# A change to a kernel

A Trainium2 kernel in raw Bass. Each change is traced through the code before it is run; then its result is given, and at the end why.

## The inputs

From the reference program:

~~~python
D_MODEL = 1024
BATCH = 1
SEQ = 2048
DEPTH = 1
GRID_W = 64
CTX_LEN = 256
N_HEADS = 8
N_KV_HEADS = 2
HEAD_DIM = 64
WINDOW = 128
BLOCK = 128
ROPE_BASE = 10000.0
M_HEADS = 4
M_DIM = 128
CHUNK = 128
CONV_W = 3
ATT_WIDTH = N_HEADS * HEAD_DIM
KV_WIDTH = N_KV_HEADS * HEAD_DIM
M_WIDTH = M_HEADS * M_DIM
MIX_WIDTH = ATT_WIDTH + M_WIDTH
IN_SPLITS = (ATT_WIDTH, KV_WIDTH, KV_WIDTH, M_WIDTH, M_WIDTH, M_WIDTH, M_WIDTH, 4 * M_HEADS)
IN_COLS = sum(IN_SPLITS)
N_EXPERTS = 16
EXPERT_FF = 512
CAPACITY = 2
EPS = 1e-6
NEG = -1e30
f32 = jnp.float32
D_MIX = D_MODEL
ATTN_HEADS = 4
QK_NOPE_DIM = 128
QK_ROPE_DIM = 64
QK_HEAD_DIM = QK_NOPE_DIM + QK_ROPE_DIM
V_HEAD_DIM = 128
ATTN_WIDTH = ATTN_HEADS * V_HEAD_DIM
Q_LORA_RANK = 256
KV_LORA_RANK = 128
ROPE_THETA = 10000.0
Q_BLOCK = 128
LRU_WIDTH = D_MIX - ATTN_WIDTH
LRU_HEADS = 4
LRU_BLOCK = LRU_WIDTH // LRU_HEADS
CONV_WIDTH = 4
LRU_C = 8.0
IN_PROJ_WIDTH = Q_LORA_RANK + KV_LORA_RANK + QK_ROPE_DIM + 2 * LRU_WIDTH
def setup_inputs(seed=0):
    out = dict(first_inputs(seed))
    for name, value in second_inputs(seed + 1).items():
        if name != "x":
            out[name + "_2"] = value
    return out
def setup_inputs(seed=0):
    import zlib
    import numpy as np
    out = dict(_drawn_inputs(seed))
    spreads = {}
    factors = {'norm1_w': 5.118,
     'norm2_w': 6.051,
     'q_norm_w': 8.0,
     'k_norm_w': 8.0,
     'sink': 8.0,
     'mlstm_norm_w': 5.51,
     'norm1_g_2': 3.895,
     'q_a_norm_2': 8.0,
     'kv_a_norm_2': 11.626,
     'q_norm_2': 8.0,
     'k_norm_2': 8.0,
     'lru_ba_2': 64.0,
     'lru_bx_2': 48.728,
     'attn_out_norm_2': 31.2,
     'lru_out_norm_2': 28.024,
     'b_router_group_2': 38.792,
     'b_router_expert_2': 45.272,
     'conv_b_2': 8.0,
     'norm2_g_2': 8.0}
    for name, (base, spread) in spreads.items():
        noise = np.random.default_rng([zlib.crc32(name.encode()), seed]).standard_normal(out[name].shape)
        drawn = base * np.exp(spread * noise) if base else spread * noise
        out[name] = __import__('jax').numpy.asarray(drawn.astype(out[name].dtype))
    for name, factor in factors.items():
        out[name] = (out[name] * factor).astype(out[name].dtype)
    return out
~~~

## The kernel

This version passes the check below. Parts that the changes do not touch are left out, as marked.

~~~python
from contextlib import ExitStack
import concourse.bass as bass
import numpy as np
from concourse import mybir
F32 = mybir.dt.float32
BF16 = mybir.dt.bfloat16
I32 = mybir.dt.int32
U32 = mybir.dt.uint32
ALU = mybir.AluOpType
ACT = mybir.ActivationFunctionType
AX = mybir.AxisListType.X
P = 128
D = 1024
# ... lines 14 to 38 left out
class Chain:
    def __init__(self, engine, sem, turn=0, per=0, first=0):
        self.engine, self.sem, self.base, self.n = engine, sem, turn * per + first, 0
# ... lines 42 to 59 left out
    def ps(self, name, shape, dt=F32):
# ... lines 61 to 66 left out
def constants(nc, K):
    K["ident"] = nc.alloc_sbuf_tensor("ident", [P, P], F32)
    K["ones"] = nc.alloc_sbuf_tensor("ones", [P, P], F32)
# ... lines 70 to 73 left out
    with nc.Block() as block:
        @block.gpsimd
        def _(pool):
            for n in ("ones", "tri_le", "tri_ge", "ident"):
# ... lines 78 to 82 left out
            pool.affine_select(out=K["tri_le"][:, :], in_=K["tri_le"][:, :], compare_op=ALU.is_ge, fill=0.0,
                               base=0, pattern=[[1, P]], channel_multiplier=-1).then_inc(cut, 1)
# ... lines 85 to 90 stand in the diff
    TURNS = M // BANK // ACROSS
    QUAD = P // ACROSS
# ... lines 93 to 96 left out
class SecondModulation:
# ... lines 98 to 113 left out
        self.K, self.vector, self.b_ada, self.norms, self.rows_out, self.banks = K, vector, b_ada, norms, rows_out, banks
# ... lines 115 to 125 left out
    def load_small(self, sp):
        sp.wait_ge(self.cleared, 1)
        sp.dma_start(self.c[:, :, 0], self.vector, allow_slow_non_contiguous=True).then_inc(self.small_in, 16)
        Q = Modulation.QUAD
# ... lines 130 to 138 left out
    def product(self, pe, n):
        Q = Modulation.QUAD
# ... lines 141 to 153 left out
    def turn(self, pe):
        pe.wait_ge(self.added, Modulation.TURNS)
        for g in range(Modulation.TURNS):
            for q in range(BANK // P):
                mm = pe.transpose(self.banks[g][:, q * P:(q + 1) * P], self.row[:, g, q * P:(q + 1) * P], self.K["ident"][:, :])
        mm.then_inc(self.turned, 1)
    def finish(self, dve):
        dve.wait_ge(self.turned, 1)
        A = Modulation.ACROSS
# ... lines 163 to 170 left out
    def put(self, sp):
        sp.wait_ge(self.added, Modulation.TURNS)
        A, Q = Modulation.ACROSS, Modulation.QUAD
# ... lines 174 to 195 left out
def first_modulation(nc, K, results, c, vectors, w_mod, b_mod, norm1, first_weights):
    A, Q = Modulation.ACROSS, Modulation.QUAD
    NV = len(vectors)
    cols, scale1 = results[0], results[1]
    with Stage(nc, "mod1") as s:
# ... lines 201 to 204 left out
        ps = s.ps("ps", [P, BANK])
        psT = s.ps("psT", [P, BANK])
# ... lines 207 to 246 left out
        def _(dve):
# ... lines 248 to 251 left out
            for v in range(NV):
                dve.tensor_copy(cols[:, 0:16, v].rearrange("p (j q) -> p j q", j=A),
                                psT[:, :].rearrange("p (q j r) -> p j q r", q=BANK // P, j=A)[:, :, :, v]).then_inc(copied, 1)
# ... lines 255 to 259 left out
class EarlyColumns:
    def __init__(self, nc, stack, name, w_in, n_fm):
        self.w = stack.enter_context(nc.sbuf_tensor(name, [P, KD, w_in.shape[1]], F32))
        self.view, self.first = w_in.rearrange("(k p) n -> p k n", p=P), w_in.shape[1] - n_fm
        self.fm_landed, self.tm_landed = nc.alloc_semaphore(f"{name}_fm_landed"), nc.alloc_semaphore(f"{name}_tm_landed")
    def load_rows(self, sp, part):
        k = slice(*((0, 4), (4, 6), (6, 8))[part])
        sp.dma_start(self.w[:, k, self.first:], self.view[:, k, self.first:]).then_inc(self.fm_landed, 16)
        sp.dma_start(self.w[:, k, 0:self.first], self.view[:, k, 0:self.first]).then_inc(self.tm_landed, 16)
# ... lines 269 to 273 left out
        self.A, self.Q = Modulation.ACROSS, Modulation.QUAD
# ... lines 275 to 313 left out
    def turn(self, pe, K, banks):
        pe.wait_ge(self.added, self.PARTS * KD)
        for r in range(self.PARTS):
            for q in range(BANK // P):
                mm = pe.transpose(banks[r][:, q * P:(q + 1) * P], self.row[:, r, q * P:(q + 1) * P], K["ident"][:, :])
        mm.then_inc(self.turned, 1)
# ... lines 320 to 335 left out
def first_projection(nc, K, groups, first_weights, late_mod, rope, q_norm, k_norm, taps, tm_out, qT_out, kT_out, conv_out, tm_k,
                     gate_rows, b_gates):
    TB, G, D2 = 2, 256, M_DIM
    w, x, x_landed = first_weights.w, first_weights.x, first_weights.x_landed
    n_cols, fm_lo, tm_chunks = w.shape[2], 768, TM1
    H, W, KEEP = HEADS + KV_HEADS, ATT_W + KV_W, ATT_W + 128
    NF, NC = FM_COLS // P, len(tm_chunks)
    NT = TB * NC
    U, NB = NF + NT, 3
    total = sum(g[1] for g in groups)
# ... lines 346 to 348 left out
    L = G + 2
# ... lines 350 to 380 left out
    with Stage(nc, "inp1") as s:
# ... lines 382 to 400 left out
        psT = s.ps("psT", [P, 4, BANK])
        psU = s.ps("psU", [P, NB, BANK])
        psX = s.ps("psX", [P, BANK])
# ... lines 404 to 441 left out
        def wait_taken(engine, g, step):
# ... lines 443 to 446 left out
            else:
                engine.wait_ge(tm_kept, g * NT + kept_order.index(step) + 1)
        def late(g, by=1):
            return not isinstance(g, int) or g >= by
# ... lines 451 to 467 left out
        first = (0, 0, 0, groups[0][0], *groups[0][2:])
        @block.sync
        def _(sp):
            def load(g, par, i, xs, A, B):
                for j in range(TB):
                    if late(g):
                        sp.wait_ge(turned, g * TB * 2 - TB * 2 + 2 * (j + 1))
                    sp.dma_start(x[:, j, :], xs[bass.ds(i * G + j * P, P), :]).then_inc(x_landed[j], 16)
# ... lines 476 to 499 left out
        def _(dve):
# ... lines 501 to 511 left out
            def rotate(b, par):
                dve.wait_ge(tm_kept, b * NT + NT)
# ... lines 514 to 547 left out
            def rotate_keys(b, par):
                c = slice(ATT_W, W)
                dve.wait_ge(tm_kept, b * NT + NC + 2)
# ... lines 551 to 615 left out
            def make_right(g, pair, n):
                at_g = g * 8 - 8 + right_order.index((pair, n))
                to = rights[pair]
# ... lines 619 to 633 left out
            def keep_step(g, step):
                wait_made(dve, g, step)
                dve.tensor_copy(tm[:, step[0], tm_at[3]:tm_at[3] + 272], step_bank(step)).then_inc(tm_kept, 1)
# ... lines 637 to 640 left out
            def fast_body(g, par, following):
# ... lines 642 to 649 left out
                dve.wait_ge(fm_kept, g * NF + NF)
# ... lines 651 to 677 left out
                dve.wait_ge(tm_kept, g * NT + kept_order.index((P3, SLIM)) + 1)
# ... lines 679 to 686 left out
                dve.wait_ge(tm_kept, g * NT + NT)
                keep_gates(g, 1)
            def body(g, par, following):
# ... lines 690 to 694 left out
                if late(g):
                    rotate(g - 1, 1 - par)
                    dve.tensor_copy(t3_gates, gates_quadrant[:, :, :]).then_inc(quadrant_saved, 1)
                    dve.wait_ge(fm_kept, g * NF + NF)
# ... lines 699 to 703 left out
                for j in range(TB):
                    if late(g):
                        dve.wait_ge(tm_stored[j], g * 16)
                    for c, lo, n, at, by in chunks_of(g):
                        u = NF + j * NC + c
                        dve.wait_ge(unit, units_before(g) + u + 1)
                        dve.tensor_copy(tm[:, j, at:at + n], psU[:, u % NB, 0:n]).then_inc(tm_kept, by)
# ... lines 711 to 719 left out
                    dve.wait_ge(tm_kept, g * NT + (j + 1) * NC)
# ... lines 721 to 733 left out
            dve.wait_ge(gated, 2 * TB * total)
# ... lines 735 to 745 left out
        def _(act):
# ... lines 747 to 764 left out
            def q_keep(b):
                if late(b):
                    act.wait_ge(q_stored, b * 48)
                for j in range(TB):
                    act.wait_ge(q_turned, b * 3 + (j + 1))
                    act.activation(oT[:, j, :, :], psX[:, :].rearrange("p (g t) -> p g t", g=4), ACT.Copy).then_inc(q_kept, 1)
                act.wait_ge(q_turned, b * 3 + 3)
                act.activation(okT[:, :, :], psX[:, 0:TB * P].rearrange("p (j t) -> p j t", j=TB), ACT.Copy).then_inc(q_kept, 1)
# ... lines 773 to 779 left out
            def k_keep_ctx(b):
                act.wait_ge(q_turned, b * 3 + 1)
                act.activation(okT[:, :, :], psX[:, 0:TB * P].rearrange("p (j t) -> p j t", j=TB), ACT.Copy).then_inc(q_kept, 1)
# ... lines 783 to 789 left out
            def k_keep(b, j):
# ... lines 791 to 793 left out
                act.activation(kt[:, j, :, :], psX[:, :].rearrange("p (h d) -> p h d", h=4), ACT.Copy).then_inc(k_kept, 1)
            def body(g, par, following):
# ... lines 796 to 800 left out
                for u in range(made_from, NF):
                    act.wait_ge(unit, units_before(g) + u + 1)
                    act.activation(fm[:, par, u, 1:1 + G], psU[:, u % NB, 0:G], ACT.Copy
                                   ).then_inc(fm_kept, 1 if u > made_from else 1 + made_from)
# ... lines 805 to 832 left out
            act.activation(kt[:, :, :, :].rearrange("p j h d -> p j (h d)"), psT[:, 0:TB, :], ACT.Copy).then_inc(k_kept, TB)
# ... lines 834 to 836 left out
            act.activation(kt_ctx[:, :, :], psT[:, 2:2 + TB, :].rearrange("p j (h d) -> p (j h) d", h=4), ACT.Copy).then_inc(k_kept, TB)
            act.wait_ge(shrunk, 1)
            act.activation(size_part, size_part, ACT.Exp).then_inc(shrunk_exped, 1)
            act.wait_ge(shrunk_exped, 1)
# ... lines 841 to 850 stand in the diff
                            pe.wait_ge(hT_ready, g * TB * 2 - TB * 2 + 2 * j + h + 1)
                        for k in range(4 * h, 4 * h + 4):
                            mm = pe.transpose(psT[:, 2 * j + h, (k % 4) * P:(k % 4 + 1) * P],
                                              x[:, j, k * P:(k + 1) * P], K["ident"][:, :])
                        mm.then_inc(turned, 1)
# ... lines 856 to 879 left out
            def fast_body(g, par, following):
# ... lines 881 to 885 left out
                for u in range(UW):
                    if u == NF and following:
                        turn(*following)
                    if u < NB and late(g, 2):
                        wait_taken(pe, g - 1, STEPS[u - NB])
                    elif u < NB:
                        pe.wait_ge(tm_kept, g * NT)
                    elif u - NB < NF:
                        pe.wait_ge(fm_kept, g * NF + u - NB + 1)
                    else:
                        wait_taken(pe, g, STEPS[u - NB - NF])
# ... lines 897 to 923 left out
            def body(g, par, following):
# ... lines 925 to 940 left out
                for u in range(made_from, U):
                    if u == NF and following:
                        turn(*following)
# ... lines 944 to 949 stand in the diff
                    same_bank = [v for v in made if v < u and v % NB == u % NB]
                    if same_bank:
                        if same_bank[-1] < NF:
                            pe.wait_ge(fm_kept, g * NF + same_bank[-1] + 1)
                        else:
                            pe.wait_ge(tm_kept, g * NT + same_bank[-1] - NF + 1)
                    elif late(g):
                        pe.wait_ge(tm_kept, g * NT)
                    for k in range(KD):
                        if u < NF:
                            mm = pe.matmul(psU[:, u % NB, 0:G], w[:, k, fm_lo + u * P:fm_lo + (u + 1) * P],
                                           hT[:, par, k, :], start=(k == 0), stop=(k == KD - 1))
                        else:
                            j, lo, n = columns[u]
                            mm = pe.matmul(psU[:, u % NB, 0:n], hT[:, par, k, j * P:(j + 1) * P], w[:, k, lo:lo + n],
                                           start=(k == 0), stop=(k == KD - 1))
                    mm.then_inc(unit, stands_for.get(u, 1))
                    if u + 1 in MOD_AFTER and not is_ctx(g):
                        r = MOD_AFTER.index(u + 1)
                        pe.wait_ge(hT_ready, g * TB * 2 + TB * 4)
                        mod.product(pe, g + 1, r, par, psT[:, r, :])
                    if u in K_AT and late(g, 2):
# ... lines 972 to 978 stand in the diff
            pe.wait_ge(silued, last)
            for j in range(TB):
                for h in range(4):
                    mm = pe.transpose(psT[:, j, h * P:(h + 1) * P], y[:, 4 + h, j * P:(j + 1) * P], K["ident"][:, :])
            mm.then_inc(k_turned, TB)
            pe.wait_ge(rotated, last * (4 * TB) + 2)
            pe.wait_ge(q_kept, last * 3)
# ... lines 986 to 997 stand in the diff
            pool.memset(fm[:, :, :, :], 0.0).then_inc(zeroed, 1)
# ... lines 999 to 1014 left out
            def put_tm(g, j):
                pool.wait_ge(tm_kept, g * NT + (kept_order.index((P3, SLIM)) + 1 if fast(g) and j == 0 else (j + 1) * NC))
# ... lines 1017 to 1036 left out
            pool.wait_ge(k_kept, total * TB)
            pool.dma_start(kv[:, 0:TB, :], x[:, 1, :].rearrange("p (j c) -> p j c", j=TB)).then_inc(k_stored, 16)
            for j in range(TB):
                pool.wait_ge(tm_stored[j], 16 * total)
            pool.wait_ge(q_stored, 48 * last + 16)
            pool.wait_ge(k_stored, 16 * total)
# ... lines 1043 to 1067 left out
        self.layer, self.direct = layer, 0 if layer == 1 else 4
# ... lines 1069 to 1139 left out
def window_attention(nc, K, tm1, qT, kT, sink, att_out, chunk_rows, gate_rows, steps, leaving):
# ... lines 1141 to 1146 left out
    with Stage(nc, "att") as s:
# ... lines 1148 to 1167 left out
        psO = s.ps("psO", [P, BANK])
        gates = GateColumns(nc, s, K, gate_rows, (psP[:, 0, :].rearrange("p (a n) -> p a n", a=2), psP[:, 1, :],
# ... lines 1170 to 1181 left out
        def late(n, by):
            return not isinstance(n, int) or n >= by
# ... lines 1184 to 1245 left out
        def _(pe):
# ... lines 1247 to 1259 left out
            def turn(n, j, g):
                if late(n, 1) or g:
                    pe.wait_ge(keptA, n * 2 * G + 2 * g)
                    pe.wait_ge(keptD, n * G + g)
                else:
                    pe.wait_ge(gates.argued, 1)
                    pe.wait_ge(gates.neg_ready, 1)
                for kv in range(KV_HEADS):
                    for c in range(4):
                        mm = pe.transpose(psP[:, kv, c * P:(c + 1) * P], p[:, g % 2, kv, c * P:(c + 1) * P], K["ident"][:, :])
                    mm.then_inc(turned, 1)
                for kv in range(KV_HEADS):
                    mm = pe.transpose(psP[:, 2, kv * P:(kv + 1) * P], p[:, g % 2, kv, 4 * P:5 * P], K["ident"][:, :])
                if g in (1, 2) and late(n, 1):
                    pe.wait_ge(r_ready, n)
                    mm = spread(1 - j, g - 1)
                mm.then_inc(turned, 1)
# ... lines 1277 to 1281 left out
            def mix(n, j, c):
# ... lines 1283 to 1289 left out
                for kv in range(KV_HEADS):
                    rows = slice(kv * HEAD, (kv + 1) * HEAD)
                    mm = pe.matmul(psO[rows, :], v[:, rows], pT[:, j, c, kv, :, :].rearrange("p g t -> p (g t)"),
# ... lines 1293 to 1295 left out
            def body(n, j):
                for g in range(G):
                    pe.wait_ge(exped, n * 2 * G + 2 * g + 2)
                    following(n, j, g, scores)
                    turn(n, j, g)
# ... lines 1301 to 1308 stand in the diff
            next(products, None)
            blocks(pe, body)
# ... lines 1311 to 1319 left out
        def _(dve):
# ... lines 1321 to 1333 left out
            def out(n, j):
# ... lines 1335 to 1338 left out
                dve.tensor_tensor(o[:, j, :], psO[:, :], rk[:, :], ALU.mult).then_inc(done, 1)
# ... lines 1340 to 1403 left out
class StepGates:
    PARTS = 3
    def __init__(self, nc, stack):
        n = ROWS // P
        self.cols = stack.enter_context(nc.sbuf_tensor("ml_cols", [P, 5, 2, n, M_HEADS], F32))
# ... lines 1409 to 1411 left out
class GateColumns:
    NC, H = ROWS // P, M_HEADS
    W = NC * H
    def __init__(self, nc, s, K, g, banks, steps):
        NC, H, W = self.NC, self.H, self.W
        self.K, self.g = K, g
# ... lines 1418 to 1434 left out
        self.psB, self.psR, self.psP, self.psM, self.psN = banks
# ... lines 1436 to 1451 left out
        turn, ma, built = self.order, self.ma, self.built
# ... lines 1453 to 1466 left out
    def part_rows(self, pool):
# ... lines 1468 to 1470 left out
        for k in range(3):
            pool.tensor_copy(part[:, k, :, :], left).then_inc(parted, 1)
            if k < 2:
                pool.wait_ge(parted, 2 * k + 1)
# ... lines 1475 to 1481 stand in the diff
        summed, built, r_ready, rowed, scanned = self.summed, self.built, self.r_ready, self.rowed, self.scanned
        backed, topped, kept, turned, mx_ready, mx_rowed = (self.backed, self.topped, self.kept, self.turned, self.mx_ready,
                                                        self.mx_rowed)
        ident, ones = K["ident"], K["ones"]
        for d in range(2):
            rhs = self.g[:, :, 8 * d + 4:8 * d + 8]
# ... lines 1488 to 1493 stand in the diff
            mm = pe.matmul(psR[0:W, d * P:(d + 1) * P], flat(cols[:, 0, d, :, :]), order[:, :], start=True, stop=True)
        mm.then_inc(rowed, 1)
        yield
        pe.wait_ge(scanned, 4)
        for d in range(2):
            mm = pe.transpose(psP[:, d * W:(d + 1) * W], pm[:, d, :], ident[0:W, 0:W])
        mm.then_inc(backed, 1)
# ... lines 1501 to 1508 stand in the diff
        mm.then_inc(mx_rowed, 1)
    def exponents(self, act):
        W, neg, arg, cols, psR, mx_rowed = self.W, self.neg, self.arg, self.cols, self.psR, self.mx_rowed
        neg_ready, argued, all_exped = self.neg_ready, self.argued, self.all_exped
        act.wait_ge(mx_rowed, 1)
        act.activation(neg[:, :, :], psR[0:W, 0:2 * P].rearrange("r (d t) -> r d t", d=2), ACT.Copy, scale=-1.0
# ... lines 1515 to 1518 left out
    def chain(self, dve):
        K, g, NC, H, W, flat = self.K, self.g, self.NC, self.H, self.W, self.flat
        b, tot, pm, dg, back, top = self.b, self.tot, self.pm, self.dg, self.back, self.top
        ma, mb, mx, mend, arg, cols = self.ma, self.mb, self.mx, self.mend, self.arg, self.cols
        psB, psR, psP, psM, psN = self.psB, self.psR, self.psP, self.psM, self.psN
# ... lines 1524 to 1535 left out
            dve.tensor_tensor_scan(pm[:, d, :], K["ones"][0:W, :], psR[0:W, d * P:(d + 1) * P], NEG, ALU.mult, ALU.max
                                   ).then_inc(scanned, 1)
# ... lines 1538 to 1567 left out
def mlstm(nc, K, fm, chunk_rows, steps, h_out, out_weights, leaving, load_gate_row):
# ... lines 1569 to 1574 left out
    with Stage(nc, "ml") as s:
# ... lines 1576 to 1590 left out
        psR = s.ps("psR", [P, BANK])
        psS = s.ps("psS", [P, BANK])
        psN = s.ps("psN", [P, 2, BANK])
        psQ = s.ps("psQ", [P, 2, BANK])
# ... lines 1595 to 1634 left out
        def _(pool):
# ... lines 1636 to 1657 left out
            for n, to in enumerate((wk_first, wk)):
                weigh_context(pool, 2 * n + 1, to).then_inc(c_weighted_back, 1)
# ... lines 1660 to 1663 left out
                if u > U0:
                    put(u - 1)
# ... lines 1666 to 1671 stand in the diff
                if x:
                    pe.wait_ge(updated, 1)
# ... lines 1674 to 1684 left out
            def scores(u):
# ... lines 1686 to 1693 left out
                pe.matmul(psR[:, :], pick[:, r:r + 1].to_broadcast([parts, P]), rows[:, :], start=True, stop=False)
                pe.matmul(psR[:, :], ident[:, :], mask[:, u % 2, :, :].rearrange("p h t -> p (h t)"), start=False, stop=True
# ... lines 1696 to 1701 stand in the diff
                for h in range(H):
                    mm = pe.matmul(psS[:, h * P:(h + 1) * P], kT[:, c, h, :], q[:, c, h, :], start=True, stop=True)
                mm.then_inc(scored, 1)
            def read_state(u):
# ... lines 1706 to 1709 left out
                for h in range(H):
                    mm = pe.matmul(bank(psQ, h), q[:, chunk(u) - SKIP, h, :], C[:, u % 2, h, :], start=True, stop=True)
# ... lines 1712 to 1721 left out
            for u in range(U0, NU + 1):
# ... lines 1723 to 1726 left out
                        grow_context(x)
                if u > U0:
# ... lines 1729 to 1734 stand in the diff
                i = u - U0
                act.wait_ge(ranged, i + 1)
                if i >= 2:
                    act.wait_ge(weighted, i - 1)
                for h in range(H):
                    ins = act.activation(E[:, u % 2, h, :], psR[:, h * P:(h + 1) * P], ACT.Exp, bias=col(0, u)[:, h:h + 1])
# ... lines 1741 to 1765 left out
        def _(dve):
# ... lines 1767 to 1796 left out
            for n, to in enumerate((wk_first, wk)):
                weigh_context(dve, 2 * n, to).then_inc(c_weighted, 1)
# ... lines 1799 to 1807 left out
EARLY_ROWS = 12
# ... lines 1809 to 1819 left out
class RowChoice:
# ... lines 1821 to 1886 left out
    def exponent(self, act, n):
        act.wait_ge(self.exp_in, n + 1)
        to = (self.gp, self.e)[n]
        act.activation(to[:, :, :], to[:, :, :], ACT.Exp).then_inc(self.exped, 1)
def out_projection(nc, name, K, layer, rows, make_rows, out_weights, scale2, shift2, n_logits, x_out, xn_out, logits_out, direct_rows,
                   mix_rows, ring=None, picks=None):
    NT = SEQ // P
# ... lines 1894 to 1902 left out
    with Stage(nc, name) as s:
# ... lines 1904 to 1914 left out
        W = rows.column_group
# ... lines 1916 to 1922 left out
        psM = s.ps("psM", [P, BANK])
        psO = s.ps("psO", [P, 2, 2, BANK])
        psX = s.ps("psX", [P, 2, BANK])
        psL = s.ps("psL", [P, BANK])
# ... lines 1927 to 2012 left out
        def _(dve):
            NF = 5 if layer == 1 else 3
# ... lines 2015 to 2073 left out
            def first_rest(t):
                dve.wait_ge(made, t + 1)
                dve.wait_ge(x_landed[t], 16)
                for h in range(2):
                    dve.tensor_tensor(xo[:, t, cols[h]], psO[:, t, h, :], x[:, t, cols[h]], ALU.add).then_inc(taken, 1)
# ... lines 2079 to 2097 left out
            def join(q, i, to, other, done, n):
                dve.wait_ge(made, made_by(q, i))
                dve.wait_ge(parted, n)
                dve.tensor_tensor(to, bank(q, i), other, ALU.add).then_inc(done, 1)
# ... lines 2102 to 2160 left out
        def _(act):
# ... lines 2162 to 2171 left out
            def keep_mix(t):
# ... lines 2173 to 2176 left out
                act.activation(normed_of(t), psM[:, :].rearrange("p (k t) -> p k t", k=4), ACT.Copy).then_inc(mixT_ready, 1)
# ... lines 2178 to 2190 left out
            def keep_across(t):
                act.wait_ge(routed_across, t + 1)
                act.activation(lgT[:, :], psL[:, 0:P], ACT.Copy).then_inc(lgT_ready, 1)
            def keep_logits(t):
                act.wait_ge(routed, t + 1)
                to, at = logits_out, t
                if picks:
                    to, at = (early_choice.lg, t) if t < EARLY_ROWS else (logits_out, t - EARLY_ROWS)
                act.activation(to[:, at, :], psL[:, 2 * P:2 * P + n_logits], ACT.Copy).then_inc(lg_ready, 1)
# ... lines 2200 to 2249 left out
        def _(pe):
# ... lines 2251 to 2273 left out
            def turn(t):
                pe.wait_ge(mix_ready, t + 1)
                if t:
                    pe.wait_ge(mixT_ready, t)
                for k in range(4):
                    mm = pe.transpose(psM[:, k * P:(k + 1) * P], mix[:, t % 2, k * P:(k + 1) * P], K["ident"][:, :])
                mm.then_inc(turned, 1)
# ... lines 2281 to 2288 left out
            def route_across(t):
# ... lines 2290 to 2295 left out
                for k in range(KD):
                    g = k % ACROSS
                    mm = pe.matmul(psL[g * W:(g + 1) * W, 0:P], wr[:, k, :], h2T[:, k, :], start=(k < ACROSS), stop=(k >= KD - ACROSS),
                                   tile_position=(0, g * W))
                mm.then_inc(routed_across, 1)
# ... lines 2301 to 2311 stand in the diff
            first_product(1)
            turn(3)
            for q in range(1, PAIRS):
# ... lines 2315 to 2340 left out
                if q == 1:
                    pe.wait_ge(right_made, 4)
# ... lines 2343 to 2351 stand in the diff
        def _(pool):
            def store(t):
# ... lines 2354 to 2357 left out
            def build_fold():
                total = K["ident"][:, 0:n_logits]
                for g in range(1, ACROSS):
                    if g > 1:
                        pool.wait_ge(folding, g - 1)
                    pool.tensor_tensor(fold[:, :], total, K["ident"][:, g * W:g * W + n_logits], ALU.add).then_inc(folding, 1)
                    total = fold[:, :]
# ... lines 2365 to 2394 left out
def choose_rows(nc, K, lg, rows_out, gates_out, mod, mod_arrays, x_rows, w_gate, shared):
    T, E = SEQ // P, EXPERTS1
    A, HALVES = P // E, T * E // P
    B = CAP // 16
# ... lines 2399 to 2402 left out
    with Stage(nc, "choose") as s:
# ... lines 2404 to 2430 left out
        ones = s.sb("ones", [P, P])
# ... lines 2432 to 2440 left out
        psT = s.ps("psT", [P, BANK])
        psC = s.ps("psC", [P, BANK])
        psF = s.ps("psF", [P, BANK])
        psM = s.ps("psM", [P, Modulation.TURNS, BANK])
# ... lines 2445 to 2473 left out
        def _(pool):
# ... lines 2475 to 2488 left out
            pool.memset(ones[:, :], 1.0).then_inc(made, 1)
# ... lines 2490 to 2523 left out
        def _(pe):
# ... lines 2525 to 2529 left out
            for h in range(HALVES):
                mm = pe.transpose(psT[:, h * P:(h + 1) * P], flat(lg[:, h * A:(h + 1) * A, :]), K["ident"][:, :])
            mm.then_inc(turned, 1)
            pe.wait_ge(made, MADE)
            for r in range(ROUNDS):
                pe.wait_ge(counted, 3 * (r + 1))
# ... lines 2536 to 2541 stand in the diff
            units(1)
# ... lines 2543 to 2545 left out
            for h in range(HALVES):
                mm = pe.transpose(psT[:, h * P:(h + 1) * P], place[:, h * P:(h + 1) * P], K["ident"][:, :])
            mm.then_inc(back, 1)
            units(3)
            for c in range(CH):
# ... lines 2551 to 2556 left out
                for t in range(c * TC, (c + 1) * TC):
                    for g in range(2):
                        k = slice(t * E + g * A, t * E + (g + 1) * A)
                        mm = pe.matmul(psF[:, g * 2 * P:(g + 1) * 2 * P], hot[:, 0, k, :].rearrange("p e h -> p (e h)"),
# ... lines 2561 to 2567 left out
            for g in range(2):
                mm = pe.transpose(psT[0:16, g * P:(g + 1) * P], got[:, g, :], K["ident"][:, :])
# ... lines 2570 to 2575 stand in the diff
            ch.done(dve.tensor_reduce(red[:, :, 0], lg[:, :, :], AX, ALU.max))
            ch.done(dve.tensor_tensor(lg[:, :, :], lg[:, :, :], red[:, :, 0:1].to_broadcast([P, T, E]), ALU.subtract))
# ... lines 2578 to 2584 left out
            ch.done(dve.tensor_copy(own[:, :], psT[:, 0:HALVES * P]))
# ... lines 2586 to 2680 left out
def experts(nc, name, K, units, J, FF, x_rows, table, wg, wu, wd, scale2, shift2, n_gates, gate_row, target, next_columns, shared):
    FB = FF // P
    N = J * P
# ... lines 2684 to 2689 left out
    BANKS = 6
# ... lines 2691 to 2700 left out
    with Stage(nc, name) as s:
# ... lines 2702 to 2728 left out
        gates = [sg[:, :], sg_second]
        ps = s.ps("ps", [P, BANKS, BANK])
        psT = s.ps("psT", [P, 2, BANK])
# ... lines 2732 to 2821 left out
        def _(pe):
            def turn(e, q):
                if e > LAST:
                    return
                r, h = divmod(q, 2)
                if q == 0:
                    pe.wait_ge(gathered[e % 2], STORES * (e // 2 + 1))
                if 4 * e + q >= 2:
                    pe.wait_ge(xT_ready, 4 * e + q - 1)
                for k in range(4 * h, 4 * h + 4):
                    mm = pe.transpose(psT[:, h, (k % 4) * P:(k % 4 + 1) * P], xg[e % 2][:, r, k * P:(k + 1) * P], K["ident"][:, :])
                mm.then_inc(turned, 1)
# ... lines 2834 to 2874 left out
            def down(e):
# ... lines 2876 to 2885 left out
                pe.wait_ge(h_left, 4 * e + 4)
                pe.wait_ge(d_right, 4 * e + 3)
# ... lines 2888 to 2895 stand in the diff
        @block.scalar
        def _(act):
            def evacuate(e, q):
# ... lines 2899 to 2902 left out
                for k in range(4 * h, 4 * h + 4):
                    ins = act.activation(xT[:, e % 2, k, r * P:(r + 1) * P], psT[:, h, (k % 4) * P:(k % 4 + 1) * P],
                                         ACT.Identity, scale=scale2[k], bias=shift2[k])
                ins.then_inc(xT_ready, 1)
            def silu(e, n):
                act.wait_ge(joined, joined_by(e, P3 if n else P2))
                act.activation(gates[n], gates[n], ACT.Silu).then_inc(silued, 1)
            def keep(e, down, to):
                act.wait_ge(made, made_by(e, P1, down))
                act.activation(to, bank(made_by(e, P1, down) - 1), ACT.Copy).then_inc(kept, 1)
# ... lines 2913 to 2926 left out
        def _(dve):
# ... lines 2928 to 3003 left out
            def join(e, i, down, to, other, n):
# ... lines 3005 to 3009 left out
                dve.tensor_tensor(to, bank(made_by(e, i, down) - 1), other, ALU.add).then_inc(joined, 1)
            def mix(e, r, up):
                dve.wait_ge(silued, 2 * e + (2 if r else 1))
                dve.wait_ge(joined, joined_by(e, P4) if r == 0 else joined_by(e, P7) - 1)
                dve.tensor_tensor(hT[:, :, r * P:(r + 1) * P], tiles(gates[r]), tiles(up), ALU.mult).then_inc(mixed, 1)
# ... lines 3015 to 3079 left out
def second_projection(nc, K, x_in, scale1, shift1, columns_in, positions, pos_row, inv, q_a_norm, kv_a_norm, w_q_b, w_kv_b, q_norm, k_norm,
                      conv_w, conv_b, w_a, b_a, w_x, b_x, lam, lru_norm, T_out, v_out, lru_out, first_head, shared, last_columns):
    TB, G, TURNS = 2, 256, SEQ // 256
    H, LB, TAPS = A_HEADS, L_W // P, 4
    NF = FM_COLS // P
    NP = NF // 2
    U = NP + TB
    L = G + TAPS - 1
# ... lines 3088 to 3090 left out
    NS, XB = len(SLOTS), 4
# ... lines 3092 to 3099 left out
    with Stage(nc, "inp2") as s:
# ... lines 3101 to 3146 left out
        psT = s.ps("psT", [P, 2, BANK])
        psU = s.ps("psU", [P, 2, BANK])
        psX = s.ps("psX", [P, XB, BANK])
# ... lines 3150 to 3167 left out
        def late(g, by=1):
            return not isinstance(g, int) or g >= by
# ... lines 3170 to 3176 left out
        last = TURNS - 1
# ... lines 3178 to 3217 left out
        def _(dve):
# ... lines 3219 to 3387 left out
            def keep_tm(g, j):
                dve.wait_ge(unit, g * U + NP + j + 1)
                dve.tensor_copy(tm[:, j, :], psU[:, j, 0:TM2_W]).then_inc(tm_kept, 1)
# ... lines 3391 to 3425 left out
        def _(act):
# ... lines 3427 to 3437 left out
            def keep_fm(g, par, m):
                act.wait_ge(unit, g * U + m + 1)
                act.activation(fm[:, par, 2 * m:2 * m + 2, TAPS - 1:L], psU[:, m % 2, :].rearrange("p (f t) -> p f t", f=2), ACT.Copy
                               ).then_inc(fm_kept, 1)
# ... lines 3442 to 3505 left out
            def norm_root(b):
# ... lines 3507 to 3509 left out
                act.activation(nrm[:, :], bank("N")[:, 0:G], ACT.Sqrt, scale=1.0 / L_W, bias=K["eps"][:, 0:1]).then_inc(norm_rooted, 1)
# ... lines 3511 to 3563 left out
            act.activation(sp_[:, 3, :], sp_[:, 3, :], ACT.Ln, bias=K["ones"][:, 0:1]).then_inc(lam_log, 1)
# ... lines 3565 to 3590 left out
        def _(pe):
            def turn(g, q):
                j, h = divmod(q, 2)
                if h == 0:
                    pe.wait_ge(x_scaled, g * TB + j + 1)
                if late(g) or q >= 2:
                    pe.wait_ge(hT_ready, g * (2 * TB) + q - 1)
                for k in range(4 * h, 4 * h + 4):
                    mm = pe.transpose(psT[:, q % 2, (k % 4) * P:(k % 4 + 1) * P], x[:, j, k * P:(k + 1) * P], K["ident"][:, :])
                mm.then_inc(turned, 1)
# ... lines 3601 to 3605 left out
            def turn_latents(b, j):
                to = free(b, f"L{j}")
# ... lines 3608 to 3611 left out
            def gates(b, k):
                to = free(b, f"G{k}")
# ... lines 3614 to 3617 left out
            def project(b, j):
                pe.wait_ge(slot_kept, b * NS + slot_at[f"L{j}"] + 1)
                for c in range(2):
                    to = free(b, f"Q{j}{c}")
# ... lines 3622 to 3624 left out
                for c in range(2):
                    to = free(b, f"K{j}{c}")
                    pe.matmul(to, lT[:, j, 2, :], wkv[:, c * BANK:(c + 1) * BANK], start=True, stop=True).then_inc(slotted, 1)
            def turn_heads(b, j):
                pe.wait_ge(rotated, b * TB + (j + 1))
                for c in range(3):
                    to = free(b, f"T{j}{c}")
# ... lines 3632 to 3638 left out
            def sum_squares(b):
                to = free(b, "N")
                pe.wait_ge(sq_summed, b + 1)
                pe.matmul(to[:, 0:G], K["ones"][:, :], lo_sq[:, 0, :], start=True, stop=True).then_inc(slotted, 1)
# ... lines 3643 to 3661 left out
            def body(g, par, follows):
# ... lines 3663 to 3665 left out
                for u in range(NF + TB):
                    if u == NF and not late(g):
# ... lines 3668 to 3673 stand in the diff
                            pe.wait_ge(tm_kept, g * TB - TB + m + 1)
                        for k in range(KD):
                            mm = pe.matmul(psU[:, m % 2, u % 2 * G:(u % 2 + 1) * G], w[:, k, TM2_W + u * P:TM2_W + (u + 1) * P],
# ... lines 3677 to 3679 left out
                    else:
                        j = u - NF
                        pe.wait_ge(fm_kept, g * NP + 3 + j)
                        for k in range(KD):
                            mm = pe.matmul(psU[:, j, 0:TM2_W], hT[:, par, k, j * P:(j + 1) * P], w[:, k, 0:TM2_W],
                                           start=(k == 0), stop=(k == KD - 1))
                        mm.then_inc(unit, 1)
                    if follows and 4 <= u < 8:
# ... lines 3688 to 3699 stand in the diff
                mm = pe.matmul(to[:, 0:G], K["ones"][:, :], r[:, k, :], start=(k == 0), stop=(k == LB - 1))
            mm.then_inc(slotted, 1)
# ... lines 3702 to 3759 left out
        self.T_in, self.v_in, self.first = T_in, v_in, first
# ... lines 3761 to 3775 left out
def latent_attention(nc, K, T_in, v_in, out, first_head, out_weights, out_rows, leaving, last_columns, lru_out):
    NT = SEQ // P
    H = A_HEADS
    NB = 5
    N = H * NT
# ... lines 3781 to 3790 left out
    with Stage(nc, "lata") as s:
# ... lines 3792 to 3802 left out
        psO = s.ps("psO", [P, 4, P])
# ... lines 3804 to 3841 left out
        def _(pe):
# ... lines 3843 to 3863 left out
            def turn(n, g):
                u = first_group[n] + g
                if u >= 2:
                    m, f = unit_of[u - 2]
                    pe.wait_ge(*kept_count(m, f))
                for c in range(4 * g, min(4 * g + 4, tile_of[n] + 1)):
                    mm = pe.transpose(psP[:, u % 2, (c % 4) * P:(c % 4 + 1) * P], p[kind[n]][:, c * P:(c + 1) * P],
                                      K["ident"][:, :])
                mm.then_inc(turned, 1)
            def mix(n, g):
                u, h = first_group[n] + g, n // NT
                if g == 0:
                    if n == 0:
# ... lines 3877 to 3882 stand in the diff
                for c in range(4 * g, min(4 * g + 4, tile_of[n] + 1)):
                    mm = pe.matmul(psO[:, n % 2, :], pT[:, u % 2, c % 4, :], v[h % 2][:, c, :],
# ... lines 3885 to 3889 left out
            for n in range(N):
# ... lines 3891 to 3946 left out
        def _(act):
# ... lines 3948 to 3960 left out
            for n in range(N):
                if kind[n] == 0:
                    for g in range(groups[n]):
                        keep(n, g, act.wait_ge, lambda to, src: act.activation(to, src, ACT.Copy))
# ... lines 3965 to 3979 left out
def route_rows(nc, K, picks, row_table, row_from, unit_experts, done_by, ring):
    T, E = SEQ // P, EXPERTS2
    T0 = EARLY_ROWS
    TH = T // 2
    with Stage(nc, "route") as s:
# ... lines 3985 to 4016 left out
        psR = s.ps("psR", [P, 2 * UNITS2])
# ... lines 4018 to 4031 left out
        halves = [slice(0, TH), slice(TH, T)]
# ... lines 4033 to 4073 left out
        def _(pe):
# ... lines 4075 to 4084 left out
            pe.matmul(psB[:, 0:BLOCKS2], K["ones"][0:E, :], below[:, :], start=True, stop=True).then_inc(below_summed, 1)
# ... lines 4086 to 4113 left out
            ch.done(dve.tensor_tensor_scan(cnt[:, 2, :], K["ones"][:, 0:E], cnt[:, 1, :], 0.0, ALU.mult, ALU.add))
# ... lines 4115 to 4164 left out
def routed_experts(nc, K, x_rows, row_table, row_from, unit_experts, done_by, ring, scale2, shift2, gate_row, out, shared):
    name, FF, FB, NU, WB, XB, UNROLL = "moe2", FF2, FF2 // P, UNITS2, SLOTS2, 2, 4
    LANES = range(LOTS)
    with Stage(nc, name) as s:
# ... lines 4169 to 4172 left out
        halves = shared.weights_of(2, 2 * D)
# ... lines 4174 to 4182 left out
        psU = s.ps("psU", [P, FB, BANK])
        psT = s.ps("psT", [P, 2, BANK])
# ... lines 4185 to 4193 left out
        def late(u, by):
            return not isinstance(u, int) or u >= by
# ... lines 4196 to 4252 left out
            def turn(u, j, q):
                if q == 0:
                    pe.wait_ge(gathered[j], u * 8 + (16 - 8 * j))
                if late(u, 1):
                    pe.wait_ge(xT_ready, u * 2 - 1 + q)
                for k in range(4 * q, 4 * q + 4):
                    mm = pe.transpose(psT[:, q, (k % 4) * P:(k % 4 + 1) * P], xg[:, j, k * P:(k + 1) * P], K["ident"][:, :])
                mm.then_inc(turned, 1)
# ... lines 4261 to 4408 left out
def hybrid_blocks(nc, A, out):
    K = {}
# ... lines 4411 to 4417 left out
    gate_rows = nc.alloc_sbuf_tensor("gate_rows", [P, ROWS // P, 16], F32)
# ... lines 4419 to 4508 left out
    I = {n: np.asarray(v) for n, v in inputs.items()}
# ... lines 4510 to 4540 left out
    feeds, A = {}, {}
# ... lines 4542 to 4544 left out
        A[n] = nc.dram_tensor(f"in_{n}", list(a.shape), mybir.dt.from_np(a.dtype), kind="ExternalInput").ap()
# ... lines 4546 to 4549 left out
~~~

## The check

Each version is built for the chip and then run in the instruction-level simulator with its race detector on. The run must end, and the outputs must be finite and agree with the reference within bounds. A version can fail by a data race, a semaphore race, a deadlock, NaN or inf, wrong values, a read of memory that it has not written, or a refusal by the build. The simulator fills memory that was never written with NaN and refuses most reads of bytes that still belong to an earlier tile.

## Change 1, to the kernel above

~~~diff
--- before.py
+++ after.py
@@ -85,6 +85,10 @@
             pool.affine_select(out=K["tri_ge"][:, :], in_=K["tri_ge"][:, :], compare_op=ALU.is_ge, fill=0.0,
                                base=0, pattern=[[-1, P]], channel_multiplier=1).then_inc(cut, 1)
             pool.wait_ge(cut, 3)
+def hold_clock(pe, K, to, n):
+    halves = K["ones"][:, :].bitcast(BF16)
+    for _ in range(n):
+        pe.matmul(to, halves[:, 0:P], halves[:, :], start=True, stop=True)
 class Modulation:
     M = 6 * D
     ACROSS = 4
@@ -841,10 +845,11 @@
             act.activation(size_part, size_part, ACT.Ln, bias=K["ones"][:, 0:1]).then_inc(shrunk_logged, 1)
         @block.tensor
         def _(pe):
-            def turn(g, par, i, xs, A, B):
+            def turn(g, par, i, xs, A, B, idle=0):
                 if late(g, 2):
                     pe.wait_ge(mod.added, g * 2 - 2)
                 for j in range(TB):
+                    hold_clock(pe, K, psU[:, NB - 1, 0:2 * P], idle)
                     pe.wait_ge(x_scaled, g * TB + j + 1)
                     for h in range(2):
                         if late(g):
@@ -944,6 +949,7 @@
                     if u == NF and not late(g):
                         pe.wait_ge(first_weights.tm_landed, 16 * 4)
                     if u == NF and is_ctx(g):
+                        hold_clock(pe, K, psT[:, 3, 0:2 * P], 20)
                         pe.wait_ge(quadrant_saved, 2)
                     if u not in made:
                         continue
@@ -972,7 +978,8 @@
                         turn_k(g - 2, K_AT.index(u), g - 1)
                     if u in Q_AT and late(g):
                         turn_q(g - 1, Q_AT.index(u))
-            turn(*first)
+            turn(*first, idle=14)
+            hold_clock(pe, K, psU[:, NB - 1, 0:2 * P], 14)
             turns(pe, body)
             mod.turn(pe, K, [psT[:, 2 + r, :] for r in range(2)])
             last = total - 1
@@ -986,12 +993,16 @@
             for j in range(TB):
                 mm = pe.transpose(psX[:, j * P:(j + 1) * P], o[:, j, ATT_W:W], K["ident"][:, :])
             mm.then_inc(q_turned, 1)
+            pe.wait_ge(fm_kept, total * NF)
+            pe.wait_ge(tm_kept, total * NT)
+            hold_clock(pe, K, psU[:, NB - 1, 0:2 * P], 26)
             pe.wait_ge(silued, total)
             pe.wait_ge(mod.copied, mod.PARTS)
             for j in range(TB):
                 for h in range(4):
                     mm = pe.transpose(psT[:, TB + j, h * P:(h + 1) * P], y_ctx[:, h, j * P:(j + 1) * P], K["ident"][:, :])
             mm.then_inc(k_turned, TB)
+            hold_clock(pe, K, psU[:, NB - 1, 0:2 * P], 46)
         @block.gpsimd
         def _(pool):
             pool.memset(tm[:, :, :], 0.0).then_inc(zeroed, 1)
@@ -1301,8 +1312,10 @@
                     if late(n, 1):
                         for c in ((0,), (1,), (2,), (3, 4))[g]:
                             mix(n - 1, 1 - j, c)
-            products = gates.products(pe)
+            hold_clock(pe, K, psO[:, 0:2 * P], 2)
+            products = gates.products(pe, psO[:, 0:2 * P])
             next(products)
+            hold_clock(pe, K, psO[:, 0:2 * P], 14)
             pe.wait_ge(fixed, 48)
             pe.wait_ge(masked, 1)
             scores(0, 0, 0)
@@ -1475,7 +1488,7 @@
                 pool.tensor_tensor(rest[:, k, :, :], left, part[:, k, :, :], ALU.subtract).then_inc(parted, 1)
                 pool.wait_ge(parted, 2 * k + 2)
                 left = rest[:, k, :, :]
-    def products(self, pe):
+    def products(self, pe, idle):
         K, W, flat = self.K, self.W, self.flat
         turn, pm, dg, back, mx, cols = self.order, self.pm, self.dg, self.back, self.mx, self.cols
         psB, psR, psP, psM, psN = self.psB, self.psR, self.psP, self.psM, self.psN
@@ -1488,6 +1501,7 @@
             for i, lhs in enumerate((K["tri_le" if d == 0 else "tri_ge"], ones)):
                 mm = pe.matmul(psB[:, i, d * W:(d + 1) * W].rearrange("p (n h) -> p n h", h=self.H), lhs[:, :], rhs, start=True, stop=True)
         mm.then_inc(summed, 1)
+        hold_clock(pe, K, idle, 12)
         pe.wait_ge(built, 3)
         pe.wait_ge(r_ready, 2)
         for d, order in enumerate((ident, turn)):
@@ -1501,8 +1515,10 @@
         for d in range(2):
             mm = pe.matmul(psM[:, d * W:(d + 1) * W], ones[0:W, :], dg[:, d, :], start=True, stop=True)
         mm.then_inc(topped, 1)
+        hold_clock(pe, K, idle, 6)
         pe.wait_ge(kept, 1)
         pe.matmul(psN[:, 0:W], turn[:, :], back[:, :], start=True, stop=True).then_inc(turned, 1)
+        hold_clock(pe, K, idle, 8)
         pe.wait_ge(mx_ready, 2)
         for d in range(2):
             mm = pe.transpose(psR[0:W, d * P:(d + 1) * P], flat(mx[:, d, :, :]), ident[:, :])
@@ -1666,6 +1682,7 @@
             put(NU - 1)
         @block.tensor
         def _(pe):
+            hold_clock(pe, K, psQ[:, 0, 0:2 * P], 24)
             pe.wait_ge(chunk_rows.landed, chunk_rows.ALL)
             def grow_context(x):
                 pe.wait_ge(c_weighted_back if x else c_weighted, 2)
@@ -1696,6 +1713,8 @@
                           ).then_inc(ranged, 1)
                 if i >= NEW:
                     return
+                if i == 0:
+                    hold_clock(pe, K, psQ[:, 0, 0:2 * P], 8)
                 pe.wait_ge(q_landed[c], 32)
                 if i:
                     pe.wait_ge(scores_kept, i)
@@ -1729,6 +1748,7 @@
                     read_state(u - 1)
                     values(u - 1)
                     grow(u - 1)
+            hold_clock(pe, K, psR[:, 0:2 * P], 12)
         @block.scalar
         def _(act):
             def exps(u):
@@ -2301,11 +2321,14 @@
             def route(t):
                 pe.wait_ge(lgT_ready, t + 1)
                 pe.matmul(psL[:, 2 * P:2 * P + n_logits], lgT[:, :], fold[:, :], start=True, stop=True).then_inc(routed, 1)
+            hold_clock(pe, K, psL[:, 0:2 * P], 12)
             first_part(0, 0)
             first_part(0, 1)
             first_part(1, 0)
             turn(0)
             first_part(1, 1)
+            if layer == 1:
+                hold_clock(pe, K, psL[:, 0:2 * P], 44)
             turn(1)
             first_product(0)
             turn(2)
@@ -2343,9 +2366,11 @@
                 multiply(q, P4, normed_of(b), t4)
                 route(b - 2)
             turn_xn(NT - 2)
+            hold_clock(pe, K, psM[:, 0:2 * P], 20)
             route_across(NT - 2)
             turn_xn(NT - 1)
             route(NT - 2)
+            hold_clock(pe, K, psM[:, 0:2 * P], 14)
             route_across(NT - 1)
             route(NT - 1)
         @block.gpsimd
@@ -2536,6 +2561,8 @@
                 pe.matmul(psC[:, 0:3], round_peers[:, :], round_cnt[:, :], start=True, stop=True).then_inc(summed, 1)
                 if r:
                     units(1)
+                if r >= 8:
+                    hold_clock(pe, K, psF[:, 0:2 * P], 6)
             pe.wait_ge(final_counted, 3)
             pe.matmul(psC[:, 4:7], flat(peers[:, :, :]), cnt[:, 0:3], start=True, stop=True)
             pe.matmul(psC[:, 8:11], flat(ahead[:, :, :]), cnt[:, 0:3], start=True, stop=True).then_inc(final_summed, 1)
@@ -2570,6 +2597,7 @@
             mm.then_inc(got_turned, 1)
             units(mod.UNITS - ROUNDS - 7)
             mod.turn(pe)
+            hold_clock(pe, K, psF[:, 0:2 * P], 32)
         @block.vector
         def _(dve):
             ch = Chain(dve, dch)
@@ -2888,8 +2916,10 @@
                 down_product(e, P7, h_of(0, 0), d_of(e, 0, 1))
                 pe.wait_ge(d_right, 4 * e + 4)
                 down_product(e, P4, h_of(1, 0), d_of(e, 1, 0))
+            hold_clock(pe, K, ps[:, BANKS - 1, 0:2 * P], 6)
             for q in range(4):
                 turn(0, q)
+            hold_clock(pe, K, ps[:, BANKS - 1, 0:2 * P], 14)
             for e in range(units):
                 up(e)
                 down(e)
@@ -3668,6 +3698,8 @@
                         pe.wait_ge(columns_in.tm_landed, 48)
                     if u < NF:
                         m = u // 2
+                        if u == 4 and not late(g):
+                            hold_clock(pe, K, psX[:, 0, 0:2 * P], 30)
                         if u % 2 == 0 and m >= 2:
                             pe.wait_ge(fm_kept, g * NP + m - 1)
                         elif u % 2 == 0 and late(g):
@@ -3688,12 +3720,17 @@
                         turn(g + 1, u - 4)
                     if late(g):
                         beside(g - 1, u)
+            hold_clock(pe, K, psU[:, 1, 0:2 * P], 34)
             for q in range(4):
                 turn(0, q)
+            hold_clock(pe, K, psU[:, 1, 0:2 * P], 14)
             pe.wait_ge(columns_in.fm_landed, 48)
             turns(pe, body)
+            pe.wait_ge(tm_kept, last * TB + TB)
             for u in range(NF + TB):
+                hold_clock(pe, K, psU[:, 0, 0:2 * P], {1: 24, 2: 18, 7: 36, 9: 70}.get(u, 0))
                 beside(last, u)
+            hold_clock(pe, K, psU[:, 0, 0:2 * P], 28)
             to = free(last, "N")
             for k in range(LB):
                 pe.wait_ge(gated_squared, k + 1)
@@ -3877,6 +3914,8 @@
                         pe.wait_ge(first_head.v_landed, 16)
                     elif n % NT == 0:
                         pe.wait_ge(v_landed[h - 1], 16)
+                    if n % NT == NT - 1 and n < N - 1:
+                        hold_clock(pe, K, psO[:, 2:4, :].rearrange("p a n -> p (a n)"), 14)
                     if n:
                         pe.wait_ge(o_ready, n)
                 pe.wait_ge(*kept_count(n, g))
~~~

### Trace

1. Hunks in order.
- `hold_clock`: n matmuls on PE, both operands a bf16 view of `K["ones"]`, output `to`, no increment.
- inp1 `turn`: `idle` argument, writes `psU[:, NB - 1, 0:2 * P]`. The ctx body writes `psT[:, 3, 0:2 * P]`. The tail adds waits on `fm_kept` and `tm_kept`, then 26 and 46 matmuls into `psU` bank 2.
- att: `psO[:, 0:2 * P]`, also passed into `products` as `idle`.
- ml: `psQ[:, 0]` at the start and at i == 0, `psR` at the end.
- out_projection: `psL` early, `psM` near the end.
- choose: `psF` in rounds r >= 8 and at the end.
- experts: `ps[:, BANKS - 1]` around the first turns.
- inp2: `psX[:, 0]`, `psU[:, 1]`, then a `tm_kept` wait and `psU[:, 0]` in the tail.
- lata: `psO[:, 2:4, :]` ahead of `pe.wait_ge(o_ready, n)`.

2. Are the operands legal? `ones` is [128, 128] fp32, so the bf16 view is [128, 256]. `halves[:, 0:P]` is 128 stationary columns, and 256 columns move. The output is 256 fp32 = 1024 bytes, inside one bank. 1.0 is 0x3F800000, so its halves are 0 and 1.0, both finite. The matrix is filled in `constants`, in an earlier block. Each group has start and stop set. The lata operand, 2 x 128 rearranged to 256, has the same size. The form is sound.

3. inp1 start. NB = 3, so the target is bank 2. The calls `turn(*first, idle=14)` and the 14 after it precede every unit, so nobody reads `psU` yet. Unit 2 later writes that bank from the same engine, and the Trainium skill's TensorE page says matmuls start and complete in program order. Other calls, `turn(*following)`, keep idle = 0, and an empty range emits nothing.

4. Does `psT[:, 3]` hold live transposes in the ctx body? `turn(*following)` at u == NF would fill bank 3 just before it. Where is ctx? `turn` waits `mod.added >= g * 2 - 2`, and turn(g) is issued in body(g - 1) before that body's products. That count needs two products from every body 0..g-2, while ctx makes none, so ctx must be last and has no following. Its own bank 3 was filled in the preceding body, whose product, as the printed body has it, waits `hT_ready >= g * TB * 2 + TB * 4`; for g = 7 that is 36, all of group 8. Products use banks 0 and 1, and `mod.turn` rewrites 2 and 3 later on PE. `gates_quadrant` is defined in left-out lines, so its place cannot be checked.

5. inp1 tail. Can PE reach `fm_kept >= total * NF`? ACT's increments `1 if u > made_from else 1 + made_from` sum to NF per group. DVE itself waits `tm_kept >= g * NT + (j + 1) * NC`, which for j = 1 is the full NT. Both totals are reached from units PE has already issued, and every printed `body` read of bank 2 is then complete.

6. att. The first two matmuls meet an empty `psO`. The `idle` calls lie between `summed`, `topped`, `turned` and their waits. If a gate bank were in `psO` it would conflict, but the tuple shows only `psP[:, 0, :]` and `psP[:, 1, :]` before the omission. No finding rests on that unseen part.

7. ml. At the start `psQ` is unused. At i == 0 no `read_state` has run; `grow_context` bank lines are left out. At the end, `values(NU - 1)` uses weights made from E, and E is made by ACT from `psR`, so that read precedes. Nothing here contradicts the change.

8. out_projection. Both `psL` calls precede the first route. At the tail `psM` was last filled by turn(NT - 1), and `multiply(q, P4, normed_of(b), t4)` reads the tile that `keep_mix` produced from `psM`, so PE consumed that copy's result before the 20 matmuls. `route_across` restarts its accumulations with `start=(k < ACROSS)`.

9. choose and experts. `psF` is first used after `back`, later than all rounds. At the end `got`, derived from it, has already been transposed. In experts, bank 5 is untouched before `up(0)`. Both close.

10. inp2. `u == 4 and not late(g)` is g = 0, where `beside` does not run, so `psX` is idle. The start calls use `psU` bank 1 before any unit. For the tail, could `tm_kept >= last * TB + TB` starve? `keep_tm(g, j)` waits only `unit`, at g * U + NP + j + 1, and those units are all issued. DVE's surrounding order is left out, but the printed code shows no cycle. After the wait, bank 0's last reader, `keep_tm(last, 0)`, is done.

11. lata. `psO = s.ps("psO", [P, 4, P])` is 4 x 128 x 4 = 2048 bytes, one bank. Results go to `psO[:, n % 2, :]`, columns 0..255, and the added output is columns 256..511 of the same bank and all four quadrants. With NT = 16, H = 4 and N = 64, the condition holds for n = 15, 31, 47. At n = 1 and n = 14 nothing is added. At n = 63 it is excluded.

12. Take n = 15. Mix(14, last) finishes slot 0, and another engine then reads slot 0 and raises `o_ready` to 15. In mix(15, 0) PE meets no v wait (15 % 16 != 0), then runs 14 matmuls into columns 256..511, and only then waits `o_ready >= 15`. Does something earlier order the read? The previous `o_ready` wait was 14, covering tile 13. `turn(15, g)` waits `kept_count` of the unit two back; for g = 0 or 1 that is a `pT` copy made at or before tile 14's last group. That copy must precede mix(14, last), so it says nothing of the read after it. The `kept_count(15, 0)` wait comes after the hold. No printed wait closes it.

13. Do disjoint columns save it? No. The skill's PSUM page says a TensorE write and a ScalarE or VectorE access in one bank x quadrant collide even at different columns, and tells authors to guard by bank. The old code agrees: with two slots it still waits `o_ready >= n`, not n - 1. The 14 matmuls of 256 columns fall just when tile 14's result is being read.

14. Weighing. The counts and startup holds close or have no printed fault. The lata hold is an unordered PE write against the output read in one bank, at n = 15, 31 and 47. It should be reported as a PSUM bank conflict. The remaining doubt is the left-out loop between mixes, and whether the detector works by bank.

Verdict before the run: it fails with a data race (chance of passing: 30 in 100).

### Result

The version failed with a data race.

~~~text
PsumBankConflict: PSUM bank conflict (core 0): DVE READ(lata_psO) and the earlier PE WRITE(lata_psO) both use PSUM bank 7, partitions 0-31, and nothing orders them: the earlier instruction is PE instruction #8560 and engine DVE is only synchronized with PE instructions through #8540.
Prior Instruction I-21931 :  PE Matmult out=[dt.float32@lata_psO_set+256:[[512, 128], [1, 256]]] in=[dt.bfloat16@ones_set:[[256, 128], [1, 256]], dt.bfloat16@ones_set:[[256, 128], [1, 128]]] start_tensor_calc=True stop_tensor_calc=True tile_size=(128, 128) tile_position=(0, 0) 
Current Instruction I-23623 : DVE TensorScalarPtr wait:S[lata_stored0]>=112 out=[dt.float32@lata_o_set:[[256, 128], [1, 128]]] in=[dt.float32@lata_psO_set:[[512, 128], [1, 128]], dt.float32@lata_tot_set+5:[[8, 128], [1, 1]]] op0=AluOpType.mult reverse0=False op1=AluOpType.bypass reverse1=False apply_transpose=False is_tensor_scalar_addr=False is_scalar_tensor_tensor=False is_tensor_tensor_scan=False negate_second_output=False  update:S[lata_o_ready]++1
~~~

## Trying a fix

Steps 12 and 13 found this fault. The reader's `lata_stored0` wait of 112 is seven stores of 16, so it reads even tile 14; PE #8560 is a hold in `mix(15, 0)`. The hold must follow `pe.wait_ge(o_ready, n)`, which that very read raises.

~~~diff
--- before.py
+++ after.py
@@ -3915,8 +3915,8 @@
                     elif n % NT == 0:
                         pe.wait_ge(v_landed[h - 1], 16)
+                    if n:
+                        pe.wait_ge(o_ready, n)
                     if n % NT == NT - 1 and n < N - 1:
                         hold_clock(pe, K, psO[:, 2:4, :].rearrange("p a n -> p (a n)"), 14)
-                    if n:
-                        pe.wait_ge(o_ready, n)
                 pe.wait_ge(*kept_count(n, g))
                 for c in range(4 * g, min(4 * g + 4, tile_of[n] + 1)):
~~~

At n = 15, 31 and 47 the hold now starts after the read of tile n - 1 has raised `o_ready` to n. The next reader needs tile n's sum, which PE issues after the hold. No count changes, and the matmuls still precede the `kept_count(n, g)` wait. The residual risk is a fault behind this one, above all in the second `out_projection`, whose `psL` and `psM` holds run after this stage. Chance of passing: 87 in 100.

The patched version passed the check.

The pass bears out the order: each lata hold now follows the read of tile n - 1. It does not show the patch safe on a chip, where it was not run. The patch cures the fault and keeps all three holds, giving up only their overlap with the `o_ready` wait. The `kept_count(n, g)` wait still follows them. That the message's pair is tile 14 and n = 15 rests on left-out lines and is likely, not certain.

## Why change 1 failed

The rule is the PSUM skill page's: a TensorE write and a VectorE read in one bank and quadrant at once raise an error even on disjoint columns. Before the change, `pe.wait_ge(o_ready, n)` stood ahead of the first PE write to the bank for each tile after tile 0. A chip is therefore exposed too, with status 1004 and wrong data in the reader if the two overlap. Not run.

The trace in hindsight. The forecast was right. Steps 11 to 13 decided it. One inference is too short: in step 4 the `mod.added` count alone would still allow the ctx group to be last but one. The product's wait `hT_ready >= g * TB * 2 + TB * 4` rules that out, since in a last group run by the printed `body` it would ask for four counts more than all groups give, so the conclusion that ctx is last holds. The message settles that the reader is DVE, which step 12 left as "another engine", and that the detector works by bank and partitions. The patched version keeps every hold, with only the lata one moved, which settles for the simulator the doubts that rested on left-out lines, among them `gates_quadrant` in step 4, the other gate banks in step 6, the bank of `grow_context` in step 7 and DVE's surrounding order in step 10. The doubt over the loop between mixes in step 14 is settled by the message, which says that nothing orders the two accesses.

To carry over. When filler matmuls are added to spare columns of a PSUM tensor, count the bytes to see which bank they share, and check that each read or write of that bank by another engine in the same quadrants is ordered before or after them. Disjoint columns give no protection.
